# A change to a kernel

A Trainium2 kernel in Tile for eight cores. Each change is traced through the code before it is run; then its result is given, and at the end why.

## The inputs

From the reference program:

~~~python
D_MODEL = 1024
BATCH = 1
SEQ = 256
DEPTH = 2
CHUNK = 64
QBLK = 128
N_ATTN_HEADS = 8
ATTN_HEAD_DIM = 64
N_IDX_HEADS = 8
IDX_HEAD_DIM = 64
TOPK_MAX = 256
N_GLA_HEADS = 4
GLA_HEAD_K = 64
GLA_HEAD_V = 128
GLA_GATE_RANK = 16
GLA_GATE_TAU = 16.0
D_FF = 2816
PLE_DIM = 256
EPS = 1e-6
ATTN_W = N_ATTN_HEADS * ATTN_HEAD_DIM
IDX_Q_W = N_IDX_HEADS * IDX_HEAD_DIM
GLA_K_W = N_GLA_HEADS * GLA_HEAD_K
GLA_V_W = N_GLA_HEADS * GLA_HEAD_V
SPLIT_SIZES = (ATTN_W, ATTN_W, ATTN_W, IDX_Q_W, IDX_HEAD_DIM, N_IDX_HEADS,
               GLA_K_W, GLA_K_W, GLA_V_W, GLA_V_W, GLA_GATE_RANK, D_MODEL, D_MODEL)
W_IN = 5720
kernel_name = "hybrid_dsa_gla_macaron_ple"
_drawn_inputs = setup_float32
def setup_float32(seed: int = 0) -> dict:
    key = jax.random.key(0)
    ks = jax.random.split(key, 24)
    nrm = lambda k, shape, fan: jax.random.normal(k, shape, jnp.float32) * (fan ** -0.5)
    gain = lambda k, shape: 1.0 + 0.01 * jax.random.normal(k, shape, jnp.float32)
    L = DEPTH
    return {
        "x": jax.random.normal(ks[0], (BATCH, SEQ, D_MODEL), jnp.float32),
        "p": jax.random.normal(ks[1], (DEPTH, BATCH, SEQ, PLE_DIM), jnp.float32),
        "w_in": nrm(ks[2], (L, D_MODEL, W_IN), D_MODEL),
        "gla_gate_w2": nrm(ks[3], (L, GLA_GATE_RANK, GLA_K_W), GLA_GATE_RANK),
        "gla_gate_b": 0.1 * jax.random.normal(ks[4], (L, GLA_K_W), jnp.float32),
        "gla_norm": gain(ks[5], (L, GLA_HEAD_V)),
        "w_branch_a": nrm(ks[6], (L, ATTN_W, D_MODEL), ATTN_W),
        "w_branch_b": nrm(ks[7], (L, GLA_V_W, D_MODEL), GLA_V_W),
        "w_out": nrm(ks[8], (L, D_MODEL, D_MODEL), D_MODEL),
        "norm_ff1": gain(ks[9], (L, D_MODEL)),
        "norm_mix": gain(ks[10], (L, D_MODEL)),
        "norm_ff2": gain(ks[11], (L, D_MODEL)),
        "norm_ple": gain(ks[12], (L, D_MODEL)),
        "ff1_w_gate": nrm(ks[13], (L, D_MODEL, D_FF), D_MODEL),
        "ff1_w_up": nrm(ks[14], (L, D_MODEL, D_FF), D_MODEL),
        "ff1_w_down": nrm(ks[15], (L, D_FF, D_MODEL), D_FF),
        "ff2_w_gate": nrm(ks[16], (L, D_MODEL, D_FF), D_MODEL),
        "ff2_w_up": nrm(ks[17], (L, D_MODEL, D_FF), D_MODEL),
        "ff2_w_down": nrm(ks[18], (L, D_FF, D_MODEL), D_FF),
        "ple_w_proj": nrm(ks[19], (L, PLE_DIM, D_MODEL), PLE_DIM),
        "ple_w_gate": nrm(ks[20], (L, D_MODEL, D_MODEL), D_MODEL),
        "norm_final": gain(ks[21], (D_MODEL,)),
    }
def setup_float32(seed=0):
    import zlib
    import numpy as np
    out = dict(_drawn_inputs(seed))
    spreads = {}
    factors = {'gla_gate_b': 3.043,
     'gla_norm': 8.0,
     'norm_ff1': 4.909,
     'norm_mix': 3.511,
     'norm_ff2': 8.0,
     'norm_ple': 8.0,
     'norm_final': 5.49}
    for name, (base, spread) in spreads.items():
        noise = np.random.default_rng([zlib.crc32(name.encode()), seed]).standard_normal(out[name].shape)
        drawn = base * np.exp(spread * noise) if base else spread * noise
        out[name] = __import__('jax').numpy.asarray(drawn.astype(out[name].dtype))
    for name, factor in factors.items():
        out[name] = (out[name] * factor).astype(out[name].dtype)
    return out
def setup_inputs():
    return {k: jnp.asarray(v).astype(jnp.bfloat16) for k, v in setup_float32(0).items()}
~~~

## The kernel

This version passes the check below. Parts that the changes do not touch are left out, as marked.

~~~python
import ml_dtypes
import numpy as np
import concourse.bass as bass
from concourse import mybir
BF = mybir.dt.bfloat16
FP = mybir.dt.float16
F32 = mybir.dt.float32
I32 = mybir.dt.int32
AF = mybir.ActivationFunctionType
OP = mybir.AluOpType
AX = mybir.AxisListType
G = [list(range(8))]
ALL = ("core_a", "core_b", "hbm")
L, S, D, R8, NR = 2, 256, 1024, 8, 32
FT = D // 128
DFF = 352
KT = ((0, 128), (128, 128), (256, 96))
EPS = 1e-6
NEG = -1.0e30
INADM = -2.0e30
O_AQ, O_AK, O_AV, O_IQ, O_IK, O_IW = 0, 512, 1024, 1536, 2048, 2112
O_GQ, O_GK, O_GV, O_GR, O_GA, O_MA, O_MB = 2120, 2376, 2632, 3144, 3656, 3672, 4696
# ... lines 23 to 42 left out
    same = (s // 64) == (t // 64)
# ... lines 44 to 62 left out
def kernel(tc, ins, outs):
# ... lines 64 to 72 left out
    with tc.sbuf_pool(name="const", bufs=1) as cp, tc.sbuf_pool(name="wts", bufs=2) as wp, \
            tc.sbuf_pool(name="act", bufs=1) as ap, tc.psum_pool(name="ps", bufs=7) as pp, tc.psum_pool(name="wps", bufs=1) as wpp:
        def ps(name):
            return pp.tile([128, 512], F32, name=name, tag="ps")
        def T(shape, dt, name, bufs=None):
            return ap.tile(shape, dt, name=name, tag=name, **({"bufs": bufs} if bufs else {}))
        xrow = cp.tile([32, D], BF, name="xrow")
        nc.sync.dma_start(out=xrow[:], in_=ins["x"][0, :, :])
        idb = cp.tile([128, 128], BF, name="idb")
        nc.scalar.dma_start(out=idb[:], in_=d_idb[:, :])
        NV = 4 * L + 1
        grow1 = cp.tile([L * 8, 128], BF, name="grow1")
# ... lines 85 to 88 left out
        def want(key, shape, bufs, parts):
            def alloc():
                if key not in Wt:
                    Wt[key] = wp.tile(shape, BF, name=key[0] + "_t", tag=key[0] if key[0] not in ("g1", "g2") else "g", bufs=bufs)
                return Wt[key]
            for cost, fn in parts:
                queue.append((cost, key, alloc, fn))
        def pump(anchor, us):
            while queue and us > 0:
                cost, _, alloc, fn = queue.pop(0)
                last[0] = anchor
                us -= cost
                t = alloc()
                for d in fn(t):
                    if anchor is not None:
                        tc.add_manual_dep(d.ins, anchor.ins.name, mybir.DependencyInfo(
                            mybir.DependencyClass.Sync, mybir.DependencyReason.DATA), reason="pace")
        last = [None]
        def W(key):
            while any(q[1] == key for q in queue):
                pump(last[0], 0.01)
            return Wt[key]
        def kp(ap_):
            return ap_.rearrange("(k p) f -> p k f", p=128)
        def ff_gu(l, f):
            def half(nm, off, k0):
                def fn(t):
                    return [nc.sync.dma_start(out=t[:, k0:k0 + 4, off:off + DFF],
                                              in_=kp(ins[f"{f}_w_{nm}"][l, :, :])[:, k0:k0 + 4, :])]
                return fn
            want(("gu", l, f), [128, 8, 2 * DFF], 3,
                 [(1.1, half("gate", 0, 0)), (1.1, half("gate", 0, 4)), (1.1, half("up", DFF, 0)), (1.1, half("up", DFF, 4))])
        def ff_dn(l, f):
            src = ins[f"{f}_w_down"]
            want(("dn", l, f), [128, 3, D], 2, [
                (1.5, lambda t: [nc.sync.dma_start(out=t[:, 0:2, :], in_=src[l, 0:256, :].rearrange("(k p) f -> p k f", p=128))]),
                (0.6, lambda t: [nc.sync.dma_start(out=t[0:96, 2, :], in_=src[l, 256:352, :])])])
        def mix_idx(l):
            w = ins["w_in"]
            want(("wik", l), [128, 8, 136], 2, [(2.2, lambda t: [
                nc.sync.dma_start(out=t[:, :, 0:64], in_=kp(w[l, :, O_IK:O_IK + 64])),
                nc.sync.dma_start(out=t[:, :, 64:136], in_=kp(w[l, :, O_IK:O_IK + 72]))])])
            want(("wiq", l), [128, 8, 512], 2, [(3.2, lambda t: [
                nc.sync.dma_start(out=t[:], in_=kp(w[l, :, O_IQ:O_IQ + 512]))])])
        def mix_own(l):
            w = ins["w_in"]
            def cols(off, n, at, mul=None):
                m = n if mul is None else mul
                def fn(t):
                    return [nc.sync.dma_start(out=t[:, :, at:at + n], in_=kp(w[l, :, bass.ds(off, n)]))]
                return fn
# ... lines 140 to 148 left out
        def mix_out(l):
            want(("wbr", l), [128, 8, 128], 2, [(1.5, lambda t: [
                nc.sync.dma_start(out=t[0:64, :, :], in_=ins["w_branch_a"][l, :, :].rearrange("(r p) f -> p r f", p=64)),
                nc.sync.dma_start(out=t[64:128, :, :], in_=ins["w_branch_b"][l, :, :].rearrange("(r p) f -> p r f", p=64))])])
            want(("wo", l), [128, D], 2, [(0.8, lambda t: [nc.sync.dma_start(out=t[:], in_=ins["w_out"][l, :, :])])])
        def ple(l):
            want(("pw", l), [128, 2, D], 1, [(1.5, lambda t: [
                nc.sync.dma_start(out=t[:], in_=kp(ins["ple_w_proj"][l, :, :]))])])
            want(("pg", l), [128, 8, D], 1, [
                (1.5, (lambda k: lambda t: [nc.sync.dma_start(out=t[:, k:k + 2, :], in_=kp(ins["ple_w_gate"][l, :, :])[:, k:k + 2, :])])(k))
                for k in (0, 2, 4, 6)])
# ... lines 160 to 169 left out
        epst = cp.tile([128, 1], F32, name="epst")
        nc.vector.memset(epst[:], EPS)
        mhalf = cp.tile([128, 2], F32, name="mhalf")
        nc.gpsimd.memset(mhalf[:], -0.5)
        pwarm = wpp.tile([128, 512], F32, name="pwarm")
        onesw = cp.tile([128, 512], BF, name="onesw")
        nc.vector.memset(onesw[:], 1.0 / D)
        onesm = onesw[:, 0:128]
        nrow = cp.tile([32, 128], BF, name="nrow")
        nc.vector.memset(nrow[:], 0.0)
        w2 = cp.tile([33, L, 64], BF, name="w2")
        nc.vector.memset(w2[:], 0.0)
        grow2 = cp.tile([(NV - L) * 8, 128], BF, name="grow2")
# ... lines 183 to 189 left out
        id16 = cp.tile([128, 128], FP, name="id16")
        idf = cp.tile([128, 128], F32, name="idf")
        c16 = cp.tile([128, 2, 512], FP, name="c16")
        c32 = cp.tile([128, 304], F32, name="c32")
        adm = cp.tile([32, 256], BF, name="adm")
        gaT = cp.tile([33, S], FP, name="gaT")
        nc.gpsimd.memset(gaT[:], 0.0)
        nc.gpsimd.memset(gaT[32:33, :], 1.0)
        prow = cp.tile([32, L, 256], BF, name="prow")
        sel16 = cp.tile([128, 32], FP, name="sel16")
        gnT = cp.tile([128, 32], F32, name="gnT")
        pT = cp.tile([128, 2 * L, NR], BF, name="pT")
        causal2, bmask = c32[:, 0:256], c32[:, 288:304]
        def late_loads(anchor):
            pump(anchor, 2.0)
            dep(nc.sync.dma_start(out=id16[:], in_=d_id[:, :]), anchor)
            dep(nc.sync.dma_start(out=c16[:], in_=d16[:, :].rearrange("p (b f) -> p b f", b=2)), anchor)
            dep(nc.sync.dma_start(out=c32[:], in_=d32[:, :]), anchor)
            dep(nc.sync.dma_start(out=adm[:], in_=dadm[bass.ds(pid, 1), :, :].rearrange("o p f -> (o p) f")), anchor)
            dep(nc.sync.dma_start(out=prow[:], in_=ins["p"][:, 0, :, :].rearrange("l r f -> r l f")), anchor)
        def dep(d, anchor):
            tc.add_manual_dep(d.ins, anchor.ins.name, mybir.DependencyInfo(
                mybir.DependencyClass.Sync, mybir.DependencyReason.DATA), reason="pace")
        with tc.manual_schedule(engines={mybir.EngineType.PE, mybir.EngineType.Activation, mybir.EngineType.DVE, mybir.EngineType.Pool}):
            xps = []
            for j in range(2):
                xp = pp.tile([128, 1024], BF, name="xp", tag="ps")
# ... lines 217 to 219 left out
            gp1 = pp.tile([128, 1024], BF, name="gp", tag="ps")
            nc.tensor.transpose(gp1[:, 0:L * 8], grow1[:], idb[0:L * 8, 0:L * 8])
            gains = cp.tile([128, NV, 8], F32, name="gains")
            nc.vector.tensor_copy(gains[:, 0:L].rearrange("p a b -> p (a b)"), gp1[:, 0:L * 8])
            def setup_gains():
                gp2 = pp.tile([128, 1024], BF, name="gp", tag="ps")
                n2 = (NV - L) * 8
                nc.tensor.transpose(gp2[:, 0:n2], grow2[:], idb[0:n2, 0:n2])
                nc.tensor.transpose(gp2[:, 128:160], nrow[:], idb[0:32, 0:32])
                nc.vector.tensor_copy(gains[:, L:].rearrange("p a b -> p (a b)"), gp2[:, 0:n2])
                nc.vector.tensor_scalar(gnT[:], gp2[:, 128:160], 0.5, None, OP.mult)
            def setup_rest():
                ppp = pp.tile([128, 1024], BF, name="ppp", tag="ps")
                for k in range(2 * L):
                    nc.tensor.transpose(ppp[:, k * NR:(k + 1) * NR], prow[:, k // 2, (k % 2) * 128:(k % 2 + 1) * 128], idb[0:32, 0:32])
                nc.vector.tensor_copy(idf[:], id16[:])
                nc.vector.tensor_copy(sel16[:], c32[:, 256:288])
                nc.vector.tensor_copy(pT[:].rearrange("p a b -> p (a b)"), ppp[:, 0:2 * L * NR])
            XT = [128, 4, NR]
            def flat(t):
                return t[:].rearrange("p a b -> p (a b)")
            def warm(n):
                for _ in range(n):
                    nc.tensor.matmul(pwarm[:], onesm, onesw[:], start=True, stop=True)
            cur = {}
            def scales(gi):
                g2 = T([128, FT, NR], F32, "g2")
                nc.gpsimd.tensor_tensor(g2[:], gains[:, gi].unsqueeze(2).to_broadcast([128, FT, NR]),
                                        cur["rs"][:].unsqueeze(1).to_broadcast([128, FT, NR]), OP.mult)
                cur["g2"] = g2
            def row_scale(xs):
                ss = ps("ss")
                for j in range(2):
                    sq = T(XT, BF, f"sq{j}")
                    nc.scalar.activation(flat(sq), xs[j], AF.Square)
                    for k in range(4):
                        nc.tensor.matmul(ss[:, 0:NR], onesm, sq[:, k, :], start=(j + k == 0), stop=(j * 4 + k == FT - 1))
                ln = T([128, NR], F32, "ln")
                nc.scalar.activation(ln[:], ss[:, 0:NR], AF.Ln, bias=epst[:, 0:1])
                rs = T([128, NR], F32, "rs", 2)
                nc.scalar.activation(rs[:], ln[:], AF.Exp, scale=-0.5)
                return ln, rs
            def inv_scale(ln):
                irs = T([128, NR], F32, "irs", 2)
                nc.scalar.activation(irs[:], ln[:], AF.Exp, scale=0.5)
                return irs
            def norm(ys):
                xg = [T(XT, FP, f"xg{j}") for j in range(2)]
                for j in range(2):
                    nc.vector.tensor_tensor(xg[j][:], ys[j].rearrange("p (a b) -> p a b", b=NR), cur["g2"][:, 4 * j:4 * j + 4], OP.mult)
                ln, rs = row_scale(ys)
                return xg, ln, rs
            def factor(ln, rs):
                f = T([128, NR], F32, "f")
                a = nc.vector.tensor_tensor(f[:], rs[:], cur["irs"][:], OP.mult)
                cur["irs"], cur["rs"] = inv_scale(ln), rs
                return f, a
            def keep(ys):
                xn = []
                for j in range(2):
                    t = T([128, 128], F32, f"x{j}", 2)
                    nc.vector.tensor_copy(t[:], ys[j])
                    xn.append(t)
                return xn
            def reduce_rows(emit, xs, us):
                dst = [T([128, R8, 128], FP, f"red{j}") for j in range(2)]
                srcs = [emit(0), emit(1)]
                with tc.collective(replica_groups=G, shared_outs=[d[:] for d in dst], sems=2) as cc:
                    incs = [cc.remote_dma_broadcast_einops(dst[j][:], srcs[j][0][:].rearrange("p s a b -> p s (a b)"),
                                                           remote_sem=cc.sems[j], rearrange="R p S f -> S p R f") for j in range(2)]
                    for j in range(2):
                        cc.wait_inc(cc.sems[j], incs[j], acquire=[dst[j][:]])
                pump(srcs[1][1], us)
                ys = []
                for j in range(2):
                    y = ps("ysum")
                    nc.tensor.matmul(y[:, 0:128], idf[:], xs[j][:], start=True, stop=False)
                    ys.append(y)
                warm(5)
                for j in range(2):
                    for r in range(R8):
                        nc.tensor.matmul(ys[j][:, 0:128], id16[:], dst[j][:, r, :], start=False, stop=(r == R8 - 1))
                return [y[:, 0:128] for y in ys]
            def evac(dst, pst, f0, nf, scale, eng):
                o = dst[:, :, f0:f0 + nf, :].rearrange("p s k r -> p k s r")
                i = pst[:, 0:nf * 256].rearrange("p (k s r) -> p k s r", k=nf, s=R8)
                for k in range(nf):
                    if eng == "act":
                        a = nc.scalar.activation(o[:, k], i[:, k], AF.Copy, scale=scale)
                    else:
                        a = nc.vector.tensor_scalar(o[:, k], i[:, k], scale, None, OP.mult)
                return a
            GROUPS = (((0, 2, "act"), (2, 2, "dve")), ((0, 2, "act"), (2, 1, "dve"), (3, 1, "act")))
            def partial(j, mm, scale):
                src = T([128, R8, 4, NR], FP, f"asrc{j}")
                psts = [ps("pd") for _ in GROUPS[j]]
                if j == 0:
                    for b in range(2):
                        mm(psts[b][:, 0:256], 2 * b, (0, 1))
                for b, (f0, nf, eng) in enumerate(GROUPS[j]):
                    for kk in range(nf):
                        mm(psts[b][:, kk * 256:(kk + 1) * 256], 4 * j + f0 + kk, (2,) if j == 0 and kk == 0 else (0, 1, 2))
                    a = evac(src, psts[b], f0, nf, scale, eng)
                return src, a
            def v3(t, n=256):
                return t[:, 0:n].rearrange("p (a b) -> p a b", b=NR)
            def ffn(l, f, ys, us, us2, gnext, first=False):
                gu = W(("gu", l, f))
                if first:
                    ln, rs = row_scale(ys)
                    xg = [T(XT, FP, f"xg{j}") for j in range(2)]
                    for j in range(2):
                        xf = T(XT, F32, f"xf{j}")
                        nc.vector.tensor_tensor(xf[:], ys[j].rearrange("p (a b) -> p a b", b=NR),
                                                gains[:, l, 4 * j:4 * j + 4].unsqueeze(2).to_broadcast(XT), OP.mult)
                        fop = nc.vector.tensor_tensor(xg[j][:], xf[:], rs[:].unsqueeze(1).to_broadcast(XT), OP.mult)
                    cur["rs"], cur["irs"] = rs, inv_scale(ln)
                else:
                    xg, ln, rs = norm(ys)
                    fr, fop = factor(ln, rs)
                hT = [T([128, R8, 4, NR], FP, f"hT{j}") for j in range(2)]
                fall = T([128, R8, NR], F32, "fall")
                dst = [t[:].rearrange("p a b c -> p a (b c)") for t in hT] + [fall[:]]
                src = [flat(xg[0]), flat(xg[1])]
                if not first:
                    src.append(fr[:])
                with tc.collective(replica_groups=G, shared_outs=dst[0:len(src)], sems=len(src)) as cc:
                    for j in range(len(src)):
                        inc = cc.remote_dma_broadcast_einops(dst[j], src[j], remote_sem=cc.sems[j], repeat="R p f -> S p R f")
                        cc.wait_inc(cc.sems[j], inc, acquire=[dst[j]])
                if first:
                    late_loads(fop)
                pump(fop, us)
                xs = keep(ys)
                nc.scalar.preload_act_table_set("silu_and_others")
                warm(7)
                if first:
                    setup_gains()
                scales(gnext)
                fa = fall[:].rearrange("p a b -> p (a b)")
                aT = T([128, 3, S], FP, "aT")
                pt = {}
                def mms(w_, c, half):
                    c0, cn = KT[c]
                    if (w_, c) not in pt:
                        pt[w_, c] = ps("pgu")
                    for k in range(4 * half, 4 * half + 4):
                        nc.tensor.matmul(v3(pt[w_, c])[0:cn], gu[:, k, w_ * DFF + c0:w_ * DFF + c0 + cn], hT[k // 4][:, :, k % 4, :],
                                         start=(k == 0), stop=(k == FT - 1))
                def gate(c):
                    cn = KT[c][1]
                    sg = T([128, S], F32, f"sg{c}")
                    if first:
                        nc.scalar.activation(sg[0:cn, :], pt[0, c][0:cn, 0:256], AF.Silu)
                        return sg
                    nc.vector.tensor_tensor(sg[0:cn, :], pt[0, c][0:cn, 0:256], fa[0:cn, :], OP.mult)
                    nc.scalar.activation(sg[0:cn, :], sg[0:cn, :], AF.Silu)
                    nc.vector.tensor_tensor(sg[0:cn, :], sg[0:cn, :], fa[0:cn, :], OP.mult)
                    return sg
                def up(c, sg):
                    cn = KT[c][1]
                    nc.vector.scalar_tensor_tensor(aT[0:cn, c, :], pt[1, c][0:cn, 0:256], 1.0 / 16, sg[0:cn, :], OP.mult, OP.mult)
# ... lines 382 to 398 left out
                def mm(o, ft, cs):
                    for c in cs:
                        cn = KT[c][1]
                        nc.tensor.matmul(o, dn[0:cn, c, ft * 128:(ft + 1) * 128], aT[0:cn, c, :], start=(c == 0), stop=(c == 2))
                if first:
                    setup_rest()
                return reduce_rows(lambda j: partial(j, mm, 8.0), xs, us2)
            H = slice(64, 128)
            def mixer(l, ys):
                mall = T([32, R8, 256], BF, "mall")
                oall = T([128, R8, S], FP, "oall")
                oaall = T([64, R8, S], FP, "oaall")
                hT = [T([128, R8, 4, NR], FP, f"hT{j}") for j in range(2)]
                ik = T([128, R8, NR], F32, "ik")
                dst = [hT[0][:].rearrange("p a b c -> p a (b c)"), ik[:], hT[1][:].rearrange("p a b c -> p a (b c)"),
                       mall[:], oall[H], oaall[:]]
                with tc.collective(replica_groups=G, shared_outs=dst, sems=6) as cc:
                    def send(i, src):
                        inc = cc.remote_dma_broadcast_einops(dst[i], src, remote_sem=cc.sems[i], repeat="R p f -> S p R f")
                        cc.wait_inc(cc.sems[i], inc, acquire=[dst[i]])
                    fin = mixer_body(l, ys, send, hT, ik, mall, oall, oaall)
                return fin()
            def mixer_body(l, ys, send, hT, ik, mall, oall, oaall):
                wik, wiq = W(("wik", l)), W(("wiq", l))
                xg, ln, rs = norm(ys)
                h = lambda k: xg[k // 4][:, k % 4, :]
                hTk = lambda k: hT[k // 4][:, :, k % 4, :]
                ikl = T([128, NR], F32, "ikl")
                pik = ps("pik")
# ... lines 428 to 449 left out
                wsel = T([128, 16], F32, "wsel")
                iwv = T([128, 2], F32, "iwv")
                for j in range(2):
                    nc.vector.scalar_tensor_tensor(wsel[:, 8 * j:8 * j + 8], piw[:, 0:8], 512.0 ** -0.5, bmask[:, 8 * j:8 * j + 8],
                                                   OP.mult, OP.mult, accum_out=iwv[:, j:j + 1])
                wab, wsg = T([128, 1], F32, "wab"), T([128, 1], F32, "wsg")
                selw = T([128, 32], FP, "selw")
                nc.scalar.activation(wab[:], iwv[:, 1:2], AF.Abs)
                nc.scalar.activation(wsg[:], iwv[:, 1:2], AF.Sign)
                nc.vector.tensor_scalar(selw[:], sel16[:], wsg[:, 0:1], None, OP.mult)
                piq = ps("piq")
                for pr in range(4):
                    for k in range(FT):
                        nc.tensor.matmul(piq[:, pr * NR:(pr + 1) * NR], wiq[:, k, pr * 128:(pr + 1) * 128], h(k),
                                         start=(k == 0), stop=(k == FT - 1))
                iq = T([128, 128], F32, "iq")
                nc.scalar.copy(iq[:], piq[:, 0:128])
                warm(2)
                hR = T([128, FT, R8, NR], FP, "hR")
                pga, pq0, pq1 = ps("pga"), ps("pq"), ps("pq")
                def proj(pst, c0, n, ks, m0=0):
                    for k in ks:
                        nc.tensor.matmul(v3(pst)[0:n], win[:, k, c0:c0 + n], hTk(k), start=(k == 0), stop=(k == FT - 1))
# ... lines 473 to 518 left out
                def rows(b):
                    for k in range(FT):
                        nc.tensor.matmul(prw[:, b * 256:(b + 1) * 256], hR[:, k, 4 * b:4 * b + 4, :].rearrange("p a b -> p (a b)"),
                                         win[:, k, 256:512], start=(k == 0), stop=(k == FT - 1))
                rows(0)
                E = T([128, 2, 512], F32, "E")
# ... lines 525 to 531 left out
                def gates(j):
                    for k in range(FT):
                        nc.tensor.matmul(v3(pm[:, j * 256:(j + 1) * 256]), win[:, k, 512 + 128 * j:640 + 128 * j], hTk(k),
                                         start=(k == 0), stop=(k == FT - 1))
# ... lines 536 to 547 left out
                nc.gpsimd.tensor_tensor(qe[H], q2, E[H, :, 0:128], OP.mult)
                nc.gpsimd.tensor_tensor(ke[H], k2, E[H, :, 128:256], OP.mult)
                send(3, msk[:])
                pump(mop, 2.0)
                nc.gpsimd.tensor_tensor(ks[H], k2[:, 0, :], E[H, 0, 384:512], OP.mult)
                nc.gpsimd.tensor_tensor(qs[H], q2[:, 1, :], E[H, 1, 384:512], OP.mult)
                nc.vector.tensor_tensor(qo[H], q2[:, :, 64:128], E[H, :, 320:384], OP.mult)
                nc.vector.tensor_tensor(ko[H], k2[:, :, 0:64], E[H, :, 256:320], OP.mult)
                gates(0)
                warm(2)
                pA = ps("pA")
                for b in range(2):
                    nc.tensor.matmul(pA[:, b * 128:(b + 1) * 128], ke[H, b, :], qe[H, b, :], start=True, stop=True)
                AT = T([128, 2, 128], FP, "AT")
                nc.vector.tensor_tensor(flat(AT), pA[:, 0:256], causal2, OP.mult)
                sgr = T([128, 2, 64], F32, "sgr")
                nc.vector.scalar_tensor_tensor(flat(sgr), flat(thr), 1.0, flat(gr), OP.add, OP.mult)
                warm(3)
                pks = pp.tile([128, 1024], FP, name="pks", tag="ps")
# ... lines 567 to 585 left out
                rst = T([128, 2], F32, "rst")
                nc.gpsimd.tensor_scalar(ssq[:], ssq[:], EPS, None, OP.add)
                nc.gpsimd.tensor_tensor(rst[:], ssq[:], mhalf[:], OP.pow)
                ob = T([128, 2, 64], FP, "ob")
                pls = [ps("pl0"), ps("pl1")]
                blk = ((1, 128, 256), (0, 0, 128))
                for b, o, n in blk:
                    nc.tensor.matmul(pls[b][:, 0:n], qT[0:64, b * 128:(b + 1) * 128], kT[0:64, 0:n], start=True, stop=False,
                                     skip_group_check=True)
                warm(3)
                osrc = T([128, S], FP, "osrc")
                thg = T([128, 512], F32, "thg")
                oasrc = T([64, S], FP, "oasrc")
                wbr, wo = W(("wbr", l)), W(("wo", l))
                for b, o, n in blk:
                    for r in range(4):
                        nc.tensor.matmul(pls[b][32 * r:32 * r + 32, 0:n], idb[0:32, 0:32], mall[:, 4 * b + r, 0:n],
                                         start=False, stop=True, tile_position=(0, 32 * r), skip_group_check=True)
                nmx = T([128, 2], F32, "nmx")
                P = T([128, 384], FP, "P")
                sm = T([128, 2], F32, "sm")
                rsm = T([128, 2], F32, "rsm")
                Dg = T([128, 2, 128], FP, "Dg")
                for b, o, n in blk:
                    nc.vector.tensor_reduce(nmx[:, b:b + 1], pls[b][:, 0:n], AX.X, OP.max, negate=True)
                for b in range(2):
                    nc.vector.scalar_tensor_tensor(ob[:, b, :], po[:, b * 128:b * 128 + 64], rst[:, b:b + 1], sgr[:, b, :], OP.mult, OP.mult)
                for b, o, n in blk:
                    nc.scalar.activation(P[:, o:o + n], pls[b][:, 0:n], AF.Exp, bias=nmx[:, b:b + 1], accum_out=sm[:, b:b + 1])
                    nc.vector.reciprocal(rsm[:, b:b + 1], sm[:, b:b + 1])
                    nc.vector.tensor_scalar(Dg[:, b, :], id16[:], rsm[:, b:b + 1], None, OP.mult)
                gates(1)
                pbt = pp.tile([128, 1024], FP, name="pbt", tag="ps")
# ... lines 619 to 623 left out
                PT = T([128, 384], FP, "PT")
# ... lines 625 to 629 left out
                pov0, pov1 = ps("pov0"), ps("pov1")
                nc.tensor.matmul(pov1[0:64, 0:128], v[:, 0, 0:64], PT[:, 128:256], start=True, stop=False)
                nc.tensor.matmul(pov1[0:64, 0:128], v[:, 1, 0:64], PT[:, 256:384], start=False, stop=True)
                nc.vector.tensor_copy(oasrc[:, 128:256], pov1[0:64, 0:128])
                nc.tensor.matmul(pov0[0:64, 0:128], v[:, 0, 0:64], PT[:, 0:128], start=True, stop=True)
                aop = nc.scalar.copy(oasrc[:, 0:128], pov0[0:64, 0:128])
                send(5, oasrc[:])
                nc.scalar.activation(thg[:], pm[:], AF.Tanh, scale=0.5)
                pump(aop, 2.0)
                nc.scalar.preload_act_table_set("natural_log_exp_and_others")
                m1 = [T([128, S], FP, f"m1{j}") for j in range(2)]
                warm(4)
                pyb = ps("pyb")
                for r in range(R8):
                    nc.tensor.matmul(pyb[:, 0:256], wbr[H, r, :], oall[H, r, :], start=(r == 0), stop=(r == R8 - 1))
                nc.vector.scalar_tensor_tensor(m1[1][:], thg[:, 256:512], 1.0, pyb[:, 0:256], OP.add, OP.mult)
# ... lines 646 to 651 left out
                for b in range(4):
                    for kk in range(2):
                        ft = 2 * b + kk
                        nc.tensor.matmul(pds[b][:, kk * 256:(kk + 1) * 256], wo[:, ft * 128:(ft + 1) * 128], m1[1][:],
                                         start=(kk == 0), stop=False, skip_group_check=True)
                def emit(j):
                    for b in (2 * j, 2 * j + 1):
                        for kk in range(2):
                            ft = 2 * b + kk
                            nc.tensor.matmul(pds[b][:, kk * 256:(kk + 1) * 256], wo[:, ft * 128:(ft + 1) * 128], m1[0][:],
                                             start=False, stop=True, skip_group_check=True)
                        a = evac(src[j], pds[b], 2 * (b % 2), 2, 0.5, "act" if b % 2 == 0 else "dve")
                    return src[j], a
                return lambda: reduce_rows(emit, xs, 2.2)
            def ple_stage(l, ys):
                pw, pgw = W(("pw", l)), W(("pg", l))
                hs, ln, rs = norm(ys)
                fr, _ = factor(ln, rs)
                if l + 1 < L:
                    scales(l + 1)
                nc.scalar.preload_act_table_set("silu_and_others")
                ppe = ps("ppe")
                for ft in range(FT):
                    for k in range(2):
                        nc.tensor.matmul(ppe[:, ft * NR:(ft + 1) * NR], pw[:, k, ft * 128:(ft + 1) * 128], pT[:, 2 * l + k, :],
                                         start=(k == 0), stop=(k == 1))
                pe = T([128, 256], F32, "pe")
                nc.scalar.activation(pe[:], ppe[:, 0:256], AF.Copy, scale=0.5)
                xn = []
                for j in range(2):
                    pgt = ps("pgt")
                    for ft in range(4):
                        for k in range(FT):
                            nc.tensor.matmul(pgt[:, ft * NR:(ft + 1) * NR], pgw[:, k, (4 * j + ft) * 128:(4 * j + ft + 1) * 128],
                                             hs[k // 4][:, k % 4, :], start=(k == 0), stop=(k == FT - 1))
                    th = T([128, 128], F32, f"th{j}")
                    nc.vector.tensor_tensor(th[:].rearrange("p (a b) -> p a b", b=NR), v3(pgt, 128),
                                            fr[:].unsqueeze(1).to_broadcast(XT), OP.mult)
                    nc.scalar.activation(th[:], th[:], AF.Tanh, scale=0.5)
                    nc.vector.scalar_tensor_tensor(th[:], th[:], 1.0, pe[:, 128 * j:128 * j + 128], OP.add, OP.mult)
                    t = T([128, 128], F32, f"xn{j}")
                    a = nc.vector.tensor_tensor(t[:], ys[j], th[:], OP.add)
                    xn.append(t)
                nc.scalar.preload_act_table_set("natural_log_exp_and_others")
                return xn
            ys = [t[:, 0:128] for t in xps]
            for l in range(L):
                ys = ffn(l, "ff1", ys, 4.5 if l == 0 else 7.0, 2.2, L + l, first=(l == 0))
                ys = mixer(l, ys)
                ys = ffn(l, "ff2", ys, 7.0, 6.0, 3 * L + l)
                ys = [t[:] for t in ple_stage(l, ys)]
            xgs = []
            sqs = []
            for j in range(2):
                xg = T(XT, F32, f"xg{j}")
                nc.vector.tensor_tensor(xg[:], ys[j].rearrange("p (a b) -> p a b", b=NR),
                                        gains[:, 4 * L, 4 * j:4 * j + 4].unsqueeze(2).to_broadcast(XT), OP.mult)
                xgs.append(xg)
# ... lines 710 to 722 left out
            nc.scalar.activation(rr[:, 0:1], ss[0:32, 0:1], AF.Ln, bias=epst[0:32, 0:1])
            nc.scalar.activation(rr[:, 1:2], rr[:, 0:1], AF.Exp, scale=-0.5)
            orow = T([32, D], BF, "orow")
            oall = wp.tile([32, R8, D], BF, name="ofin", tag="pg", bufs=1)
            nc.scalar.activation(orow[:, 0:512], pfs[0][0:32, :], AF.Copy, scale=rr[:, 1:2])
            nc.vector.tensor_scalar(orow[:, 512:1024], pfs[1][0:32, :], rr[:, 1:2], None, OP.mult)
            with tc.collective(replica_groups=G, shared_outs=[oall[:]], sems=2) as cc:
                incs = [cc.remote_dma_broadcast_einops(oall[:, :, 512 * j:512 * j + 512], orow[:, 512 * j:512 * j + 512],
                                                       remote_sem=cc.sems[j], repeat="R p f -> S p R f") for j in range(2)]
                for j in range(2):
                    cc.wait_inc(cc.sems[j], incs[j], acquire=[oall[:, :, 512 * j:512 * j + 512]])
            for j in range(2):
                nc.sync.dma_start(out=out[0].rearrange("(a r) f -> r a f", r=32)[:, :, 512 * j:512 * j + 512],
                                  in_=oall[:, :, 512 * j:512 * j + 512])
~~~

## The check

Each version is built for the chip and then run in the instruction-level simulator with its race detector on. The run must end, and the outputs must be finite and agree with the reference within bounds. A version can fail by a data race, a semaphore race, a deadlock, NaN or inf, wrong values, a read of memory that it has not written, or a refusal by the build. The simulator fills memory that was never written with NaN and refuses most reads of bytes that still belong to an earlier tile. Tile gives a tile its slot at its first write; tiles of one tag take their slots in the order in which the code first writes them, while other ready work may be reordered; a deadlock over slots is found when the kernel is built. The race detector takes semaphore waits and drains, with what follows from them, as order. Queue order serves between TensorE's matmuls and transposes, except in the row-tile case below; on another engine it does not order a compute instruction's write after an earlier compute instruction's read, whatever the distance. It also counts as data races, when nothing orders them, two engines on one PSUM bank and 32-partition quadrant, reads included; two matmuls from different row tiles of one tiling mode into one bank and quadrant; and two Pool instructions in which different Q7 cores both read or both write the same 16 partitions, the cores being counted from each operand's start partition. A wait on an engine's compute instruction covers its earlier compute instructions. Most reads of SBUF or PSUM bytes last written under another tensor's name are refused, padding included.

## Change 1, to the kernel above

~~~diff
--- before.py
+++ after.py
@@ -281,15 +281,46 @@
                     nc.vector.tensor_copy(t[:], ys[j])
                     xn.append(t)
                 return xn
+            class Block:
+                def __init__(self, tiles, reduce):
+                    self.n = 2 if reduce else 0
+                    self.red = [T([128, R8, 128], FP, f"red{j}", 2) for j in range(self.n)]
+                    self.dst = [t[:] for t in self.red] + tiles
+                    self.cm = tc.collective(replica_groups=G, shared_outs=self.dst, sems=len(self.dst))
+                    self.cc = self.cm.__enter__()
+                def put(self, i, src, **kw):
+                    inc = self.cc.remote_dma_broadcast_einops(self.dst[i], src, remote_sem=self.cc.sems[i], **kw)
+                    self.cc.wait_inc(self.cc.sems[i], inc, acquire=[self.dst[i]])
+                def send(self, i, src):
+                    self.put(self.n + i, src, repeat="R p f -> S p R f")
+                def scatter(self, j, src):
+                    self.put(j, src, rearrange="R p S f -> S p R f")
+                def close(self):
+                    self.cm.__exit__(None, None, None)
+            def ff_bufs():
+                st = {"hT": [T([128, R8, 4, NR], FP, f"hT{j}", 2) for j in range(2)], "fall": T([128, R8, NR], F32, "fall", 2)}
+                return st, [t[:].rearrange("p a b c -> p a (b c)") for t in st["hT"]] + [st["fall"][:]]
+            def mix_bufs():
+                st = {"hT": [T([128, R8, 4, NR], FP, f"hT{j}", 2) for j in range(2)], "ik": T([128, R8, NR], F32, "ik"),
+                      "mall": T([32, R8, 256], BF, "mall"), "oall": T([128, R8, S], FP, "oall"), "oaall": T([64, R8, S], FP, "oaall")}
+                h = [t[:].rearrange("p a b c -> p a (b c)") for t in st["hT"]]
+                return st, [h[0], st["ik"][:], h[1], st["mall"][:], st["oall"][H], st["oaall"][:]]
+            def end_bufs():
+                t = wp.tile([32, R8, D], BF, name="ofin", tag="pg", bufs=1)
+                return {"out": t}, [t[:, :, 512 * j:512 * j + 512] for j in range(2)]
+            H = slice(64, 128)
+            def advance(bufs):
+                cur["blk"].close()
+                cur["st"], tiles = bufs()
+                cur["blk"] = Block(tiles, True)
             def reduce_rows(emit, xs, us):
-                dst = [T([128, R8, 128], FP, f"red{j}") for j in range(2)]
+                blk = cur["blk"]
+                dst = blk.red
                 srcs = [emit(0), emit(1)]
-                with tc.collective(replica_groups=G, shared_outs=[d[:] for d in dst], sems=2) as cc:
-                    incs = [cc.remote_dma_broadcast_einops(dst[j][:], srcs[j][0][:].rearrange("p s a b -> p s (a b)"),
-                                                           remote_sem=cc.sems[j], rearrange="R p S f -> S p R f") for j in range(2)]
-                    for j in range(2):
-                        cc.wait_inc(cc.sems[j], incs[j], acquire=[dst[j][:]])
-                pump(srcs[1][1], us)
+                for j in range(2):
+                    blk.scatter(j, srcs[j][0][:].rearrange("p s a b -> p s (a b)"))
+                if us:
+                    pump(srcs[1][1], us)
                 ys = []
                 for j in range(2):
                     y = ps("ysum")
@@ -323,7 +354,7 @@
                 return src, a
             def v3(t, n=256):
                 return t[:, 0:n].rearrange("p (a b) -> p a b", b=NR)
-            def ffn(l, f, ys, us, us2, gnext, first=False):
+            def ffn(l, f, ys, us, us2, gnext, bufs, nwarm, first=False):
                 gu = W(("gu", l, f))
                 if first:
                     ln, rs = row_scale(ys)
@@ -337,25 +368,21 @@
                 else:
                     xg, ln, rs = norm(ys)
                     fr, fop = factor(ln, rs)
-                hT = [T([128, R8, 4, NR], FP, f"hT{j}") for j in range(2)]
-                fall = T([128, R8, NR], F32, "fall")
-                dst = [t[:].rearrange("p a b c -> p a (b c)") for t in hT] + [fall[:]]
-                src = [flat(xg[0]), flat(xg[1])]
+                blk, hT, fall = cur["blk"], cur["st"]["hT"], cur["st"]["fall"]
+                for j in range(2):
+                    blk.send(j, flat(xg[j]))
                 if not first:
-                    src.append(fr[:])
-                with tc.collective(replica_groups=G, shared_outs=dst[0:len(src)], sems=len(src)) as cc:
-                    for j in range(len(src)):
-                        inc = cc.remote_dma_broadcast_einops(dst[j], src[j], remote_sem=cc.sems[j], repeat="R p f -> S p R f")
-                        cc.wait_inc(cc.sems[j], inc, acquire=[dst[j]])
+                    blk.send(2, fr[:])
                 if first:
                     late_loads(fop)
                 pump(fop, us)
                 xs = keep(ys)
                 nc.scalar.preload_act_table_set("silu_and_others")
-                warm(7)
+                warm(nwarm)
                 if first:
                     setup_gains()
                 scales(gnext)
+                advance(bufs)
                 fa = fall[:].rearrange("p a b -> p (a b)")
                 aT = T([128, 3, S], FP, "aT")
                 pt = {}
@@ -403,22 +430,10 @@
                 if first:
                     setup_rest()
                 return reduce_rows(lambda j: partial(j, mm, 8.0), xs, us2)
-            H = slice(64, 128)
             def mixer(l, ys):
-                mall = T([32, R8, 256], BF, "mall")
-                oall = T([128, R8, S], FP, "oall")
-                oaall = T([64, R8, S], FP, "oaall")
-                hT = [T([128, R8, 4, NR], FP, f"hT{j}") for j in range(2)]
-                ik = T([128, R8, NR], F32, "ik")
-                dst = [hT[0][:].rearrange("p a b c -> p a (b c)"), ik[:], hT[1][:].rearrange("p a b c -> p a (b c)"),
-                       mall[:], oall[H], oaall[:]]
-                with tc.collective(replica_groups=G, shared_outs=dst, sems=6) as cc:
-                    def send(i, src):
-                        inc = cc.remote_dma_broadcast_einops(dst[i], src, remote_sem=cc.sems[i], repeat="R p f -> S p R f")
-                        cc.wait_inc(cc.sems[i], inc, acquire=[dst[i]])
-                    fin = mixer_body(l, ys, send, hT, ik, mall, oall, oaall)
-                return fin()
-            def mixer_body(l, ys, send, hT, ik, mall, oall, oaall):
+                blk, st_ = cur["blk"], cur["st"]
+                send = blk.send
+                hT, ik, mall, oall, oaall = (st_[n] for n in ("hT", "ik", "mall", "oall", "oaall"))
                 wik, wiq = W(("wik", l)), W(("wiq", l))
                 xg, ln, rs = norm(ys)
                 h = lambda k: xg[k // 4][:, k % 4, :]
@@ -454,9 +469,6 @@
                                                    OP.mult, OP.mult, accum_out=iwv[:, j:j + 1])
                 wab, wsg = T([128, 1], F32, "wab"), T([128, 1], F32, "wsg")
                 selw = T([128, 32], FP, "selw")
-                nc.scalar.activation(wab[:], iwv[:, 1:2], AF.Abs)
-                nc.scalar.activation(wsg[:], iwv[:, 1:2], AF.Sign)
-                nc.vector.tensor_scalar(selw[:], sel16[:], wsg[:, 0:1], None, OP.mult)
                 piq = ps("piq")
                 for pr in range(4):
                     for k in range(FT):
@@ -464,6 +476,9 @@
                                          start=(k == 0), stop=(k == FT - 1))
                 iq = T([128, 128], F32, "iq")
                 nc.scalar.copy(iq[:], piq[:, 0:128])
+                nc.scalar.activation(wab[:], iwv[:, 1:2], AF.Abs)
+                nc.scalar.activation(wsg[:], iwv[:, 1:2], AF.Sign)
+                nc.vector.tensor_scalar(selw[:], sel16[:], wsg[:, 0:1], None, OP.mult)
                 warm(2)
                 hR = T([128, FT, R8, NR], FP, "hR")
                 pga, pq0, pq1 = ps("pga"), ps("pq"), ps("pq")
@@ -548,13 +563,18 @@
                 nc.gpsimd.tensor_tensor(qe[H], q2, E[H, :, 0:128], OP.mult)
                 nc.gpsimd.tensor_tensor(ke[H], k2, E[H, :, 128:256], OP.mult)
                 send(3, msk[:])
-                pump(mop, 2.0)
+                pump(mop, 4.0 if l == 0 else 2.5)
                 nc.gpsimd.tensor_tensor(ks[H], k2[:, 0, :], E[H, 0, 384:512], OP.mult)
                 nc.gpsimd.tensor_tensor(qs[H], q2[:, 1, :], E[H, 1, 384:512], OP.mult)
                 nc.vector.tensor_tensor(qo[H], q2[:, :, 64:128], E[H, :, 320:384], OP.mult)
                 nc.vector.tensor_tensor(ko[H], k2[:, :, 0:64], E[H, :, 256:320], OP.mult)
                 gates(0)
-                warm(2)
+                pls = [ps("pl0"), ps("pl1")]
+                qblk = ((1, 128, 256), (0, 0, 128))
+                for b, o, n in qblk:
+                    nc.tensor.matmul(pls[b][:, 0:n], qT[0:64, b * 128:(b + 1) * 128], kT[0:64, 0:n], start=True, stop=False,
+                                     skip_group_check=True)
+                warm(1)
                 pA = ps("pA")
                 for b in range(2):
                     nc.tensor.matmul(pA[:, b * 128:(b + 1) * 128], ke[H, b, :], qe[H, b, :], start=True, stop=True)
@@ -587,17 +607,12 @@
                 nc.gpsimd.tensor_scalar(ssq[:], ssq[:], EPS, None, OP.add)
                 nc.gpsimd.tensor_tensor(rst[:], ssq[:], mhalf[:], OP.pow)
                 ob = T([128, 2, 64], FP, "ob")
-                pls = [ps("pl0"), ps("pl1")]
-                blk = ((1, 128, 256), (0, 0, 128))
-                for b, o, n in blk:
-                    nc.tensor.matmul(pls[b][:, 0:n], qT[0:64, b * 128:(b + 1) * 128], kT[0:64, 0:n], start=True, stop=False,
-                                     skip_group_check=True)
-                warm(3)
+                warm(1)
                 osrc = T([128, S], FP, "osrc")
                 thg = T([128, 512], F32, "thg")
                 oasrc = T([64, S], FP, "oasrc")
                 wbr, wo = W(("wbr", l)), W(("wo", l))
-                for b, o, n in blk:
+                for b, o, n in qblk:
                     for r in range(4):
                         nc.tensor.matmul(pls[b][32 * r:32 * r + 32, 0:n], idb[0:32, 0:32], mall[:, 4 * b + r, 0:n],
                                          start=False, stop=True, tile_position=(0, 32 * r), skip_group_check=True)
@@ -606,11 +621,11 @@
                 sm = T([128, 2], F32, "sm")
                 rsm = T([128, 2], F32, "rsm")
                 Dg = T([128, 2, 128], FP, "Dg")
-                for b, o, n in blk:
+                for b, o, n in qblk:
                     nc.vector.tensor_reduce(nmx[:, b:b + 1], pls[b][:, 0:n], AX.X, OP.max, negate=True)
                 for b in range(2):
                     nc.vector.scalar_tensor_tensor(ob[:, b, :], po[:, b * 128:b * 128 + 64], rst[:, b:b + 1], sgr[:, b, :], OP.mult, OP.mult)
-                for b, o, n in blk:
+                for b, o, n in qblk:
                     nc.scalar.activation(P[:, o:o + n], pls[b][:, 0:n], AF.Exp, bias=nmx[:, b:b + 1], accum_out=sm[:, b:b + 1])
                     nc.vector.reciprocal(rsm[:, b:b + 1], sm[:, b:b + 1])
                     nc.vector.tensor_scalar(Dg[:, b, :], id16[:], rsm[:, b:b + 1], None, OP.mult)
@@ -634,6 +649,7 @@
                 nc.tensor.matmul(pov0[0:64, 0:128], v[:, 0, 0:64], PT[:, 0:128], start=True, stop=True)
                 aop = nc.scalar.copy(oasrc[:, 0:128], pov0[0:64, 0:128])
                 send(5, oasrc[:])
+                advance(ff_bufs)
                 nc.scalar.activation(thg[:], pm[:], AF.Tanh, scale=0.5)
                 pump(aop, 2.0)
                 nc.scalar.preload_act_table_set("natural_log_exp_and_others")
@@ -662,7 +678,7 @@
                                              start=False, stop=True, skip_group_check=True)
                         a = evac(src[j], pds[b], 2 * (b % 2), 2, 0.5, "act" if b % 2 == 0 else "dve")
                     return src[j], a
-                return lambda: reduce_rows(emit, xs, 2.2)
+                return reduce_rows(emit, xs, 0)
             def ple_stage(l, ys):
                 pw, pgw = W(("pw", l)), W(("pg", l))
                 hs, ln, rs = norm(ys)
@@ -692,13 +708,16 @@
                     t = T([128, 128], F32, f"xn{j}")
                     a = nc.vector.tensor_tensor(t[:], ys[j], th[:], OP.add)
                     xn.append(t)
+                warm(5)
                 nc.scalar.preload_act_table_set("natural_log_exp_and_others")
                 return xn
             ys = [t[:, 0:128] for t in xps]
+            cur["st"], tiles = ff_bufs()
+            cur["blk"] = Block(tiles[0:2], False)
             for l in range(L):
-                ys = ffn(l, "ff1", ys, 4.5 if l == 0 else 7.0, 2.2, L + l, first=(l == 0))
+                ys = ffn(l, "ff1", ys, 4.5 if l == 0 else 9.0, 0, L + l, mix_bufs, 7 if l == 0 else 3, first=(l == 0))
                 ys = mixer(l, ys)
-                ys = ffn(l, "ff2", ys, 7.0, 6.0, 3 * L + l)
+                ys = ffn(l, "ff2", ys, 8.5, 6.0, 3 * L + l, ff_bufs if l + 1 < L else end_bufs, 7)
                 ys = [t[:] for t in ple_stage(l, ys)]
             xgs = []
             sqs = []
@@ -723,14 +742,12 @@
             nc.scalar.activation(rr[:, 0:1], ss[0:32, 0:1], AF.Ln, bias=epst[0:32, 0:1])
             nc.scalar.activation(rr[:, 1:2], rr[:, 0:1], AF.Exp, scale=-0.5)
             orow = T([32, D], BF, "orow")
-            oall = wp.tile([32, R8, D], BF, name="ofin", tag="pg", bufs=1)
+            oall = cur["st"]["out"]
             nc.scalar.activation(orow[:, 0:512], pfs[0][0:32, :], AF.Copy, scale=rr[:, 1:2])
             nc.vector.tensor_scalar(orow[:, 512:1024], pfs[1][0:32, :], rr[:, 1:2], None, OP.mult)
-            with tc.collective(replica_groups=G, shared_outs=[oall[:]], sems=2) as cc:
-                incs = [cc.remote_dma_broadcast_einops(oall[:, :, 512 * j:512 * j + 512], orow[:, 512 * j:512 * j + 512],
-                                                       remote_sem=cc.sems[j], repeat="R p f -> S p R f") for j in range(2)]
-                for j in range(2):
-                    cc.wait_inc(cc.sems[j], incs[j], acquire=[oall[:, :, 512 * j:512 * j + 512]])
+            for j in range(2):
+                cur["blk"].send(j, orow[:, 512 * j:512 * j + 512])
+            cur["blk"].close()
             for j in range(2):
                 nc.sync.dma_start(out=out[0].rearrange("(a r) f -> r a f", r=32)[:, :, 512 * j:512 * j + 512],
                                   in_=oall[:, :, 512 * j:512 * j + 512])
~~~

### Trace

1. Hunks in order.
- A `Block` class enters and exits a collective by hand. `red{j}` goes to two slots. `ff_bufs`, `mix_bufs`, `end_bufs` and `advance` are new, and `hT{j}` and `fall` go to two slots.
- `reduce_rows` scatters into `cur["blk"].red` instead of opening its own collective.
- `ffn` sends through the open block, calls `advance(bufs)` after `scales(gnext)`, and takes `nwarm`.
- `mixer` loses its own collective and merges with `mixer_body`. `wab`, `wsg` and `selw` come after the `iq` copy. The `pls` tiles and their first matmuls move up to just after `gates(0)`. `advance(ff_bufs)` follows `send(5, ...)`.
- Pump budgets and warm counts change. `ofin`, tag `pg`, is created by `end_bufs` during the last ffn. The last sends use `cur["blk"]`.

2. Index arithmetic. The first block has `reduce=False`, so `n=0` and `dst` is hT0, hT1, with two semaphores. `first` sends only j = 0 and 1, which matches. The mixer block has n=2 and six tiles, so eight semaphores: `send(0..5)` uses 2..7 and `scatter` uses 0 and 1. An ff block has n=2 and three tiles, with sends at 2, 3, 4. The end block has n=2 and two tiles, with sends at 2 and 3. Each semaphore of a block has one `put`, so no wait can be met by another transfer's increment inside a block. This closes.

3. Does a reduce land in the right block? In ffn, `advance(bufs)` comes before `reduce_rows`, so the ff1 reduce of layer 0 uses the mixer block's `red`. The mixer calls `advance(ff_bufs)` before its own reduce and uses the ff block's `red`. Every block after the first has exactly one reduce. `send = blk.send` is bound before the mixer's advance, and `send(5, ...)` is issued before that advance. This closes.

4. Are two slots enough for `hT`? Layer 0: ff1 uses slot 0, the mixer takes slot 1 while ff1's `mms` still read slot 0. The ff2 tiles then want slot 0, whose last readers are ff1's matmuls, upstream of the mixer's input. Layer 1 continues the alternation. `fall` in the first block is never written, and the `first` path of `gate` returns before reading `fa`; its later uses have `blk.send(2, fr[:])`. `red` alternates likewise, and each old one is consumed by its `ysum` matmuls before the slot comes round. `ik`, `mall`, `oall` and `oaall` keep one slot, but layer 1's block opens in ff1 of layer 1, after layer 0's mixer has finished. These close.

5. PSUM. The `pls` pair now lives beside `pm`, `pA`, `pks` and `po`, seven tiles of tag `ps` at most by the printed names if `prw` has been evacuated. Each tile is one bank, since [128,512] F32 is 2 KiB. The early group has `start=True` in its own bank, and the Trainium skill's page on PSUM limits the clear to that bank and its quadrants, so `pA` and the transposes do not disturb `pls`. The later mask matmuls use `start=False` on the same columns, as before. Part of the tile sequence is left out, so the exact slot count is not formed here. Both `piw`-derived scalars are still written before `selw`.

6. Space. The second slots add 2 x 2 KiB for `red`, 2 x 2 KiB for `hT` and 1 KiB for `fall`: 9 KiB. The total cannot be formed from the printed lines.

7. Now `end_bufs`. Its tile is `wp.tile([32, R8, D], BF, name="ofin", tag="pg", bufs=1)`, one slot of 16 KiB. The other user of that tag is `want(("pg", l), [128, 8, D], 1, ...)`, the PLE gate weights, read in `ple_stage` by `pgw[:, k, ...]`. Before the change `ofin` came into use after `ple_stage(1)` had been emitted, so the slot was free once its matmuls had run.

8. When does it come now? At l = 1 the call `ffn(l, "ff2", ys, 8.5, 6.0, ..., end_bufs, 7)` runs `advance(end_bufs)`, before ff2's gate matmuls. `Block.__init__` passes `self.dst`, with both `red` tiles and both halves of `ofin`, to a single `tc.collective` and enters it at once. Peers write into `shared_outs`, so a core must own those bytes before it announces readiness. Is `ofin` perhaps claimed only at the later `send`? A peer's write needs the receiver's buffer to be free, and the block has one entry covering all of `dst`. The purpose of opening early is that the announcement goes out early. The printed lines show no separate readiness per tile.

9. Case one: the weights `("pg", 1)` are loaded before the advance, by `pump(fop, 8.5)` or earlier. The slot is theirs until `ple_stage(1)` reads them through its last `pgt` matmul. Entering the end block needs that slot. `reduce_rows` of ff2 scatters through this same block, so its transfers wait for the entry. `ple_stage(1)` needs `ys` from this reduce through `norm(ys)`. The chain is: `ofin` waits for the `pgt` matmuls, these wait for `ys`, `ys` waits for `red`, and `red` waits for the block that includes `ofin`. It closes on itself.

10. Case two: some or all of the `pg` parts are pumped after the advance, by the 6.0 in `reduce_rows` or by `W(("pg", l))`. If no part has been written by then, `ofin` takes the slot first. Then the weight DMAs wait for its release, which comes after the final `out` DMA. That DMA needs `orow`, which needs `ple_stage(1)`, which needs the weights. This is also a cycle. The order of the queue is left out, but both orders end the same way.

11. Does layer 0 meet it? There `bufs` is `ff_bufs`, and `("pg", 0)` is released by `ple_stage(0)` before layer 1's weights need the slot. Only the last ffn is affected.

12. Remaining places. The output DMAs come after `close()`, and each half of `ofin` is acquired in `put`. `xg` sources are as before, and the scatter reads `asrc` or the mixer's `src` after evacuation. No unordered access appears.

13. Weighing. The cycle over the single `pg` slot is met on every order of the weight loads, provided that entering a collective claims its shared outputs. SBUF space (9 KiB more) and the PSUM slot order of `pls` are only possible faults. The forecast is a deadlock over slots, found when the kernel is built.

Verdict before the run: it deadlocks (chance of passing: 24 in 100).

### Result

The version deadlocked.

~~~text
concourse.bass_interp.DeadlockException: Deadlock detected!
Tile ofin_1954 (needed by I-1957, InstRemoteDMABroadcastHostgenTriggerAnt from kernel.py::290) is waiting for a slot of tag 'pg' of pool 'wts' (bufs=1); all of that tag's slots are held by pg_t_1935.
If the tiles on a line above must be live at the same time, raise bufs= for their tag or give some of them another tag.
Core 0, ins I-1958, InstRegisterAlu from kernel.py::290 deadlocked waiting for instruction I-1957, InstRemoteDMABroadcastHostgenTriggerAnt from kernel.py::290 to start in instruction I-1958
Core 0, ins I-2069, InstRemoteDMABroadcastHostgenTriggerAnt from kernel.py::292 deadlocked waiting for instruction I-1957, InstRemoteDMABroadcastHostgenTriggerAnt from kernel.py::290 to complete in instruction I-2069
Core 0, ins I-2069, InstRemoteDMABroadcastHostgenTriggerAnt from kernel.py::292 deadlocked waiting for instruction I-1958, InstRegisterAlu from kernel.py::290 to start in instruction I-2069
Core 0, ins I-2070, InstRemoteWaitInc from kernel.py::293 deadlocked waiting for instruction I-2069, InstRemoteDMABroadcastHostgenTriggerAnt from kernel.py::292 to complete in instruction I-2070
Core 0, ins I-2070, InstRemoteWaitInc from kernel.py::293 deadlocked waiting for instruction I-1957, InstRemoteDMABroadcastHostgenTriggerAnt from kernel.py::290 to start in instruction I-2070
Core 0, ins I-2071, InstRemoteDMABroadcastHostgenTriggerAnt from kernel.py::292 deadlocked waiting for instruction I-2070, InstRemoteWaitInc from kernel.py::293 to start in instruction I-2071
Core 0, ins I-2072, InstRemoteWaitInc from kernel.py::293 deadlocked waiting for instruction I-2071, InstRemoteDMABroadcastHostgenTriggerAnt from kernel.py::292 to complete in instruction I-2072
Core 0, ins I-2072, InstRemoteWaitInc from kernel.py::293 dead
~~~

## Trying a fix

Step 9 holds: `ofin_1954`, needed by I-1957 of line 290, `self.cm.__enter__()`, waits for the one `pg` slot of `pg_t_1935`. `end_bufs` must use bytes whose readers precede ff2: both `wiq` slots, last read by layer 1's `piq` matmuls, fit its two 8 KiB halves.

~~~diff
--- before.py
+++ after.py
@@ -307,6 +307,6 @@
                 return st, [h[0], st["ik"][:], h[1], st["mall"][:], st["oall"][H], st["oaall"][:]]
             def end_bufs():
-                t = wp.tile([32, R8, D], BF, name="ofin", tag="pg", bufs=1)
-                return {"out": t}, [t[:, :, 512 * j:512 * j + 512] for j in range(2)]
+                ts = [wp.tile([32, R8, 512], BF, name=f"ofin{j}", tag="wiq", bufs=2) for j in range(2)]
+                return {"out": ts}, [t[:] for t in ts]
             H = slice(64, 128)
             def advance(bufs):
@@ -751,3 +751,3 @@
             for j in range(2):
                 nc.sync.dma_start(out=out[0].rearrange("(a r) f -> r a f", r=32)[:, :, 512 * j:512 * j + 512],
-                                  in_=oall[:, :, 512 * j:512 * j + 512])
+                                  in_=oall[j][:])
~~~

Entry now waits only for the `piq` matmuls of the two mixers, which feed ff2 and need nothing from the end block, so the cycle is gone. Each half is 8 x 512 x 2 bytes = 8 KiB, the size of a `wiq` tile, so the pool does not grow. A race between the blocks opened early is a risk that the deadlock may have hidden; it leaves a pass likely, not certain. Chance of passing: 77 in 100.

The patched version passed the check.

The run confirms that the cycle is gone and that no second fault fails the check; the patched version was not run on a chip. The patch cures the fault and keeps the early entry. "must use bytes whose readers precede ff2" is too strict: a separate tag could serve if space allows. "both `wiq` slots, last read by layer 1's `piq` matmuls" is false of one: layer 0's read that slot last. "Entry now waits only for the `piq` matmuls" leaves out the block's two `red` tiles, whose slots wait for the `ysum` matmuls of layer 1's ff1 reduce; these precede ff2 as well. That no left-out line uses `wiq` was assumed.

## Why change 1 failed

The rule comes from the message: entering a collective needs a slot for each SBUF tile among its shared outputs, even one whose transfer is sent much later. That the tag has a single slot comes from `tag="pg", bufs=1`.

Before the change the reduce had a collective of its own, holding only `red`, and `ofin` was made after the PLE stage. Nothing that freed the gate weights then depended on the collective that held `ofin`.

On a chip. The build stops while the instructions are being ordered, so no program exists and nothing reaches a chip.

The trace in hindsight. The forecast was right, and step 9 decided it. Its premise in step 8, that entry claims all of `dst`, was an inference that the printed lines did not prove; the trigger at the entry line settles it. The message shows case one; step 10's other order was not run. Step 5's count of seven PSUM tiles is false as written: the `pls` pair with `pm`, `pA`, `pks` and `po` makes six. The true slot count and step 6's space total rest on left-out lines. The patched version keeps the early `pls` and the 9 KiB of second slots and passes, so neither doubt stops the build.

To carry over. When a collective is opened earlier and shared by several transfers, list every tile in `shared_outs` and check that none needs a tag whose slots are all held by tiles that are freed only by work that depends on a transfer of that same collective.
